# A change to a kernel

A Trainium2 kernel in raw Bass. Each change is traced through the code before it is run; then its result is given, and at the end why.

## The inputs

From the reference program:

~~~python
D_MODEL = 1024
BATCH = 1
SEQ = 512
DEPTH = 2
DEC_BATCH = 8
DEC_SEQ = 4
PAST_LEN = 2048
PAGE_SIZE = 128
N_A_LAYERS = DEPTH // 2
N_B_LAYERS = DEPTH - N_A_LAYERS
DN_HEADS = 6
DN_DK = 128
DN_DV = 128
DN_QK_W = DN_HEADS * DN_DK
DN_V_W = DN_HEADS * DN_DV
CONV_W = 4
CONV_CH = 2 * DN_QK_W + DN_V_W
DELTA_CHUNK = 64
MLA_HEADS = 6
Q_LORA = 384
KV_LORA = 256
QK_NOPE = 128
QK_ROPE = 64
V_HEAD = 128
MLA_SCALE = (QK_NOPE + QK_ROPE) ** -0.5
ROPE_THETA = 10000.0
Q_BLOCK = 128
MEM_TOKENS = 256
MEM_HEADS = 4
MEM_HD = 64
MEM_W = MEM_HEADS * MEM_HD
N_GROUPS = 4
EXP_PER_GROUP = 8
N_EXPERTS = N_GROUPS * EXP_PER_GROUP
TOP_K = 2
EXPERT_FF = 256
EPS = 1e-6
IN_A = CONV_CH + DN_V_W + 2 * DN_HEADS + MEM_W
OUT_A = DN_V_W + MEM_W
IN_B = Q_LORA + MEM_W
OUT_B = MLA_HEADS * V_HEAD + MEM_W
kernel_name = "yoco_gdn_mla_hmoe_decode_step"
F32 = jnp.float32
~~~

The reference program's inputs, by name, type and shape:

~~~text
x_prompt: float32 [1, 512, 1024]
x_sample: float32 [8, 4, 1024]
mem_prompt: float32 [1, 256, 1024]
state_delta: float32 [1, 8, 6, 128, 128]
cache_conv: float32 [1, 8, 3, 2304]
cache_kv_latent: float32 [160, 128, 256]
cache_k_rope: float32 [160, 128, 64]
cache_mem_k: float32 [2, 8, 256, 4, 64]
cache_mem_v: float32 [2, 8, 256, 4, 64]
page_table: int32 [8, 16]
g_mix: float32 [2, 1024]
g_ffn: float32 [2, 1024]
g_final: float32 [1024]
w_in_a: float32 [1, 1024, 3340]
conv_w: float32 [1, 4, 2304]
a_log: float32 [1, 6]
dt_bias: float32 [1, 6]
g_onorm: float32 [1, 128]
w_out_a: float32 [1, 1024, 1024]
g_kv_in: float32 [1024]
w_dkv: float32 [1024, 320]
g_kv_latent: float32 [256]
w_uk: float32 [256, 6, 128]
w_uv: float32 [256, 6, 128]
w_in_b: float32 [1, 1024, 640]
g_q: float32 [1, 384]
w_uq: float32 [1, 384, 1152]
w_out_b: float32 [1, 1024, 1024]
g_mem: float32 [2, 1024]
w_mem_k: float32 [2, 1024, 256]
w_mem_v: float32 [2, 1024, 256]
w_router_group: float32 [2, 1024, 4]
b_router_group: float32 [2, 4]
w_router_expert: float32 [2, 1024, 32]
b_router_expert: float32 [2, 32]
w_exp_gate: float32 [2, 32, 1024, 256]
w_exp_up: float32 [2, 32, 1024, 256]
w_exp_down: float32 [2, 32, 256, 1024]
~~~

## The kernel

This version passes the check below. Parts that the changes do not touch are left out, as marked.

~~~python
import itertools
from contextlib import ExitStack
import numpy as np
import concourse.bass as bass
from concourse import mybir
P = 128
F32 = mybir.dt.float32
I32 = mybir.dt.int32
U32 = mybir.dt.uint32
ALU = mybir.AluOpType
ACT = mybir.ActivationFunctionType
AX = mybir.AxisListType.X
D = 1024
DJ = D // P
SEQ, DB, DS = 512, 8, 4
NS = DB * DS
T = SEQ + NS
NC_P = SEQ // P
# ... lines 19 to 23 left out
QL, KL, RP = 384, 256, 64
NE, NG, EPG, FF = 32, 4, 8, 256
SLOTS = 64
EPS = 1e-6
BIG = 1e30
PAST = 2048
PAGE = 128
# ... lines 31 to 36 stand in the diff
    i, j = np.arange(P)[:, None], np.arange(P)[None, :]
    parts = {}
    parts["ident"] = (i == j)
    parts["upper"] = (i <= j)
    parts["lower_big"] = np.where(i > j, 0.0, BIG)
    parts["upper_neg"] = np.where(i <= j, 0.0, -BIG)
# ... lines 43 to 56 left out
    for name, f in (("cos", np.cos), ("sin", np.sin)):
        a = np.zeros((NCH * P, RP // 2), np.float32)
        a[:T] = f(ang)
        parts[name] = a.reshape(NCH, P, RP // 2).transpose(1, 0, 2).reshape(P, -1)
    parts["experts"] = np.broadcast_to(np.arange(NE)[None, :], (P, NE))
# ... lines 62 to 68 stand in the diff
    hq = np.arange(P)[:, None, None] % DS
    bb, tt = np.arange(DB)[None, :, None], np.arange(NS)[None, None, :]
    parts["new_keys"] = np.where((tt // DS == bb) & (tt % DS <= hq), 0.0, -BIG).reshape(P, -1)
    parts["same_row"] = (i % 32 == j % 32)
    parts["eighth"] = np.arange(P)[:, None] % 8
# ... lines 74 to 78 left out
    return at, np.ascontiguousarray(np.concatenate([np.asarray(a, np.float32) for a in parts.values()], 1))
# ... lines 80 to 82 left out
        self.eng, self.sem, self.n = eng, sem, 0
# ... lines 84 to 87 left out
def wait_after(eng, sem, value):
    if value > 0:
        eng.wait_ge(sem, value)
def build(nc, I, O, debug=()):
    ctx = ExitStack()
    with ctx:
# ... lines 94 to 96 left out
        def sem(name):
            s = nc.alloc_semaphore(name=name)
            stage_sems.append(s)
            return s
# ... lines 101 to 104 left out
        pp = [ctx.enter_context(nc.psum_tensor(f"pp{i}", [P, 1024], F32)) for i in range(4)]
        V, S, TE, G = nc.vector, nc.scalar, nc.tensor, nc.gpsimd
        consts = sb("consts", [P, CONSTS.shape[1]])
        def const(name):
            at, n = CONST_AT[name]
            return consts[:, at:at + n]
        ident, ones = const("ident"), const("ones")
        def bc(ap, axis, n):
            a = ap.unsqueeze(axis)
            shape = list(a.shape)
            shape[axis] = n
            return a.to_broadcast(shape)
# ... lines 117 to 128 left out
        def load(eng, slot, name, *pairs):
            for dst, src in pairs:
                eng.dma_start(dst, src).then_inc(s_ring[slot], 16)
# ... lines 132 to 137 left out
        def slot3(slot, n, j=DJ):
# ... lines 139 to 163 left out
        class Norm:
            def __init__(self, tag, src, rows, gain_to, where, kept_rows=None, sums=None):
# ... lines 166 to 173 left out
                self.squares, self.dve, self.root, self.scaled, self.turned, self.kept = (
                    sem(f"{tag}_{m}") for m in ("squares", "dve", "root", "scaled", "turned", "kept"))
# ... lines 176 to 194 left out
            def scale(self, dve, c):
                r = self.rows[c]
                if c >= self.nb:
                    dve.wait_ge(self.turned, c - self.nb + 1)
                V.tensor_scalar(self.xn[:r, c % self.nb, :], self.src[:r, c, :], self.ss[:r, c:c + 1], None, ALU.mult).then_inc(self.scaled, 1)
            def keep(self, dve, c):
                r = self.rows[c]
                dve.wait_ge(self.turned, c + 1)
                for g, dst in self.gain_to:
                    V.tensor_tensor(dst[:, :, offset(c):offset(c) + r], pp[c % 2][:].rearrange("p (j t) -> p j t", j=DJ)[:, :, :r],
                                    bc(gains[:, g, :], 2, r), ALU.mult).then_inc(self.kept, 1)
# ... lines 206 to 247 left out
        xs = nc.dram_tensor("normed_rows", (T, D), F32, kind="Internal").ap()
        ys = nc.dram_tensor("expert_rows", ((NE + OVER) * SLOTS, D), F32, kind="Internal").ap()
        over_rows = nc.dram_tensor("over_table", (P, 1), I32, kind="Internal").ap()
        over_tok = nc.dram_tensor("over_tokens", (OVER, SLOTS), I32, kind="Internal").ap()
# ... lines 252 to 270 left out
        s_mm, s_ev, s_tr, s_k, s_st, s_k0 = (sem(f"memkv_{m}") for m in ("product", "kept", "turned", "keys", "stored", "router_zeros"))
        with nc.Block() as block:
            @block.sync
            def _(sp):
# ... lines 275 to 299 left out
                for n in range(4):
                    l, m = divmod(n, 2)
                    sp.wait_ge(s_ev, n + 1)
                    for k, o in ((0, "mem_k_prompt"), (1, "mem_v_prompt")):
                        sp.dma_start(O[o][l, 0].rearrange("m h d -> m (h d)")[m * P:(m + 1) * P, :],
                                     kv[:, n, k * MEM:(k + 1) * MEM]).then_inc(s_st, 16)
                sp.wait_ge(s_st, 16 * 8)
# ... lines 307 to 398 left out
        IN = ctx.enter_context(ExitStack())
# ... lines 400 to 407 left out
        zero = sb("zero_rows", [SLOTS, D // 4], where=IN)
# ... lines 409 to 411 left out
        with nc.Block() as block:
            s_c, s_mm, s_raw, s_ch, s_sum, s_silu, s_tail, s_tr, s_tok, s_free, s_z, s_zk, s_st, s_zero, s_zrow, s_sq = (
                sem(f"in_{m}") for m in ("cache", "product", "raw", "chain", "summed", "silu", "tail", "turned", "rows", "slot_free", "z", "z_kept", "stored", "zeroed", "zero_row", "squares"))
            @block.sync
            def _(sp):
                sp.dma_start(cache_in[:], I["cache_conv"][0].rearrange("b r c -> (b r) c")).then_inc(s_c, 16)
                sp.wait_ge(s_zrow, 1)
                for q in range(4):
                    sp.dma_start(ys[NE * SLOTS:, q * 256:(q + 1) * 256].rearrange("(j s) d -> s j d", s=SLOTS), bc(zero[:], 1, OVER)).then_inc(s_st, 16)
                for n, (slot, name, a, b) in enumerate((((0, "v", 1536, Z0)), (1, "z", Z0, R0), (0, "rest", R0, R0 + NR))):
                    sp.wait_ge(s_free, n + 1)
                    load(sp, slot, name, (slot3(slot, b - a), w_in[:, :, a:b]))
                sp.wait_ge(s_tok, NT)
                sp.dma_start(O["cache_conv_prompt"][0, 0], cache_out[0:3, :]).then_inc(s_st, 16)
                sp.dma_start(O["cache_conv_sample"][0].rearrange("b r c -> (b r) c"), cache_out[3:27, :]).then_inc(s_st, 16)
                sp.wait_ge(s_st, 96)
            @block.gpsimd
            def _(pool):
                G.memset(zero[:], 0.0).then_inc(s_zrow, 1)
            @block.tensor
            def _(pe):
                def turn(n):
                    pe.wait_ge(s_silu, 2 * (n + 1))
# ... lines 435 to 441 left out
                for n in range(NT):
# ... lines 443 to 456 left out
                    if ct == 5:
                        pe.wait_ge(s_mm, n + 1)
                        pe.sem_inc(s_free, 1)
# ... lines 460 to 463 left out
                for c, r in enumerate(ROWS):
# ... lines 465 to 472 left out
                    ins.then_inc(s_z, 1)
# ... lines 474 to 479 left out
                ins.then_inc(s_z, 1)
                for pr in range(2):
# ... lines 482 to 485 left out
                    ins.then_inc(s_z, 1)
            @block.vector
            def _(dve):
# ... lines 489 to 492 left out
                for n in range(NT):
# ... lines 494 to 504 left out
                    dve.sem_inc(s_raw, 1)
# ... lines 506 to 517 left out
                dve.wait_ge(s_z, NCH + 1)
# ... lines 519 to 521 left out
                for pr in range(2):
                    dve.wait_ge(s_z, NCH + 2 + pr)
                    chain(V.tensor_copy(all_tokens(qmT[:, pr, :]), halves(pp[1 - pr])))
            @block.scalar
            def _(act):
# ... lines 527 to 552 left out
                for c, r in enumerate(ROWS):
                    act.wait_ge(s_z, c + 1)
# ... lines 555 to 580 left out
        with ExitStack() as cx:
# ... lines 582 to 584 left out
            s_a, s_d, s_t, s_k, s_g, s_n = (sem(f"prep_{m}") for m in ("act", "dve", "turned", "kept", "sums", "scaled"))
# ... lines 586 to 666 left out
        def delta_chunk(tag, c, r):
# ... lines 668 to 670 left out
            W = DN_H * r
# ... lines 672 to 675 left out
            s_pe, s_d, s_a, s_g = (sem(f"{tag}_{m}") for m in ("pe", "dve", "act", "pool"))
            return levels, upper, lower, tk, W, heads, ph, s_pe, s_d, s_a, s_g
        def delta_solve(tag, c, r, pe_tail, dve_tail, act_tail, sync_tail, pool_tail):
            levels, upper, lower, tk, W, heads, ph, s_pe, s_d, s_a, s_g = delta_chunk(tag, c, r)
# ... lines 680 to 790 left out
        with nc.Block() as block:
            @block.tensor
            def _(pe):
                def step(g, kind, c, lv=0):
# ... lines 795 to 876 left out
            def _(act):
                act.wait_ge(s_gs, 1)
                squares_at = itertools.count()
                def step(g, kind, c, lv=0):
                    at, xt, gt = (group(t[c % 2], g) for t in (AT2, XT2, GT2))
                    if kind == "ga":
                        act.wait_ge(d_G[g], c + 1)
                        act.activation(group(A, g), group(A, g), ACT.Exp, scale=-1.0).then_inc(d_exp[g], 1)
                        act.activation(gt, gt, ACT.Exp).then_inc(d_exp[g], 1)
                    elif kind == "at":
                        act.wait_ge(d_fill[g], NTH[kind, c])
                        act.activation(at, bank(0, g), ACT.Copy).then_inc(d_free[g], 1)
                    elif kind == "inv":
                        act.wait_ge(d_inv[g], NL * c + lv + 1)
                        if lv < NL - 1:
                            act.activation(group(X, g), bank(2, g), ACT.Copy).then_inc(d_X[g], 1)
                        act.activation(xt, bank(3, g), ACT.Copy).then_inc(d_XT[g], 1)
                    elif kind == "w":
                        act.wait_ge(d_fill[g], NTH[kind, c])
                        act.activation(group(w_rows, g), bank(0, g), ACT.Copy, scale=-1.0).then_inc(d_free[g], 1)
                    elif kind == "err":
                        act.wait_ge(d_fill[g], NTH[kind, c])
                        act.activation(group(e_rows, g), bank(0, g), ACT.Copy).then_inc(d_free[g], 1)
                    elif kind == "upd":
                        act.wait_ge(d_free[g], NTH["out", c])
                        for i in range(GH):
                            h = GH * g + i
                            wait_after(act, s_sq, next(squares_at))
                            act.activation(o_junk[:], rows_o[:, c, h * P:(h + 1) * P], ACT.Square, accum_out=gs[:, c, h:h + 1]).then_inc(s_sq, 1)
                both_lanes(step)
            @block.vector
            def _(dve):
# ... lines 909 to 911 left out
                def step(g, kind, c, lv=0):
                    d = chain[g]
                    hg = slice(GH * g, GH * (g + 1))
                    gt, xt, at = (group(t[c % 2], g) for t in (GT2, XT2, AT2))
                    A_, X_, Y_ = (group(t, g) for t in (A, X, Y))
                    b0 = bank(0, g)
                    orow = rows_o[:, c, GH * g * P:GH * (g + 1) * P].rearrange("p (h d) -> p h d", h=GH)
                    if kind == "off":
                        dve.wait_ge(d_off[g], NL * c + lv + 1)
                        V.copy_predicated(group(step_of[lv], g), level[lv], bank(1, g)).then_inc(d_Z[g], 1)
                        return
                    if kind == "init":
                        dve.wait_ge(d_A[g], c + 1)
                        wait_after(dve, d_off[g], NL * c)
                        d(V.tensor_tensor(X_, A_, masks["level1"], ALU.mult))
                        V.tensor_tensor(X_, X_, masks["ident"], ALU.add).then_inc(d_X0[g], 1)
                        dve.wait_ge(d_free[g], NTH["at", c])
                        d(V.tensor_tensor(xt, at, masks["level1T"], ALU.mult))
                        V.tensor_tensor(xt, xt, masks["ident"], ALU.add).then_inc(d_XT0[g], 1)
                        return
                    if kind in ("ga", "gb", "gc", "read", "out", "upd"):
                        dve.wait_ge(d_fill[g], NTH[kind, c])
                    if kind == "ga":
                        V.tensor_tensor(Y_, b0, bc(G_[:, c, hg], 2, P), ALU.subtract).then_inc(d_free[g], 1)
                        dve.wait_ge(d_free[g], NTH[kind, c])
                        d(V.scalar_tensor_tensor(A_, Y_, 0.0, masks["lower_big"], ALU.max, ALU.add))
                        V.scalar_tensor_tensor(gt, Y_, 0.0, masks["upper_neg"], ALU.min, ALU.add).then_inc(d_G[g], 1)
                    elif kind == "gb":
                        dve.wait_ge(d_exp[g], 2 * c + 1)
                        V.tensor_tensor(A_, A_, b0, ALU.mult).then_inc(d_free[g], 1)
                        dve.wait_ge(d_free[g], NTH[kind, c])
                        V.scalar_tensor_tensor(A_, A_, -1.0, bc(beta[:, c, hg], 2, P), ALU.mult, ALU.mult).then_inc(d_A[g], 1)
                    elif kind == "gc":
                        dve.wait_ge(d_exp[g], 2 * c + 2)
                        V.tensor_tensor(gt, gt, b0, ALU.mult).then_inc(d_free[g], 1)
                    elif kind == "read":
                        V.tensor_tensor(orow, b0, bc(eG[:, c, hg], 2, P), ALU.mult).then_inc(d_free[g], 1)
                    elif kind == "out":
                        V.tensor_tensor(orow, orow, b0, ALU.add).then_inc(d_free[g], 1)
                    elif kind == "upd":
                        for i in range(GH):
                            h = GH * g + i
                            ins = V.scalar_tensor_tensor(state[:, h, :], state[:, h, :], dec[:, c, h:h + 1], b0[:, i, :], ALU.mult, ALU.add)
                        ins.then_inc(d_free[g], 1)
# ... lines 956 to 968 left out
        def s_sync(sp, s_pe, s_d, s_a, s_g, n_lv):
            sp.dma_start(O["state_delta_prompt"][0, 0].rearrange("h k v -> k h v"), state[:]).then_inc(s_state, 16)
            B = 12 + 3 * n_lv
# ... lines 972 to 984 left out
        def store_s(sp, h, s_d, B):
            sp.wait_ge(s_d, B + 4 * (h + 1))
            sp.dma_start(O["state_delta_sample"][0, :, h].rearrange("b k v -> k b v"), sS[h % SB]).then_inc(s_sout[h % SB], 16)
        def s_pe_tail(pe, s_pe, s_d, s_a, s_g, n_lv):
            B = 12 + 3 * n_lv
            def first(h):
                k, o = h % 2, (h % 2) * 512
# ... lines 992 to 998 stand in the diff
                        TE.matmul(pp[2][NS:2 * NS, o:o + P], XT[0:NS, h, 0:NS], Vb[0:NS, h, :], start=False, stop=False)
                ins.then_inc(s_first, 1)
# ... lines 1001 to 1006 stand in the diff
                ins.then_inc(s_second, 1)
            pe.wait_ge(s_g, 3)
            first(0)
            for h in range(DN_H):
# ... lines 1011 to 1027 left out
        def s_pool_tail(pool, s_g):
# ... lines 1029 to 1031 left out
            for h in range(DN_H):
# ... lines 1033 to 1035 left out
                G.tensor_tensor(qwm[:, k, :, 0:NS], bc(qkT[:, h, SEQ:T], 1, DB), rowm, ALU.mult).then_inc(s_qw, 1)
                G.tensor_tensor(qwm[:, k, :, NS:2 * NS], bc(wts[:, h, :], 1, DB), rowm, ALU.mult).then_inc(s_qw, 1)
                if h >= 2:
                    pool.wait_ge(s_second, h - 1)
                G.tensor_tensor(km[k], bc(Kd[0:NS, h, :], 1, DB), bc(const("col_of")[0:NS, :], 2, P), ALU.mult).then_inc(s_km, 1)
# ... lines 1041 to 1057 left out
        with nc.Block() as block:
            s_a, s_d, s_g, s_t, s_k = (sem(f"gate_{m}") for m in ("act", "dve", "gated", "turned", "kept"))
            @block.scalar
            def _(act):
                act.wait_ge(s_d, 1)
                act.activation(gs[:], gs[:], ACT.Sqrt).then_inc(s_a, 1)
                for n in range(DN_H):
                    act.wait_ge(s_t, n + 1)
                    act.activation(mergedT[:, n, 0:SEQ], pp[n % 2][:, 0:SEQ], ACT.Copy)
                    act.activation(mergedT[:, n, SEQ:T], pp[n % 2][:, 512:512 + NS], ACT.Copy).then_inc(s_k, 1)
            @block.vector
            def _(dve):
                d = Chain(dve, s_d)
                d(V.tensor_scalar(gs[:], gs[:], 1.0 / P, EPS, ALU.mult, ALU.add))
                dve.wait_ge(s_a, 1)
# ... lines 1073 to 1079 left out
            def _(pe):
                for n in range(DN_H):
# ... lines 1082 to 1086 left out
                    TE.transpose(pp[n % 2][:, 512:512 + NS], rows_o[0:NS, NC_P, n * P:(n + 1) * P], ident[0:NS, 0:NS]).then_inc(s_t, 1)
        def memory_attention(l, qmT, mkc, mvc, KT, pr, prT, Zq, stat):
            s_in, s_s, s_m, s_x, s_p, s_t, s_e, s_o, s_k, s_kt, s_kk, s_z, s_d = (
                sem(f"mem{l}_{m}") for m in ("cache_in", "scores", "max", "exp", "probs", "turned", "turned_kept", "out", "merged",
                                             "keys_turned", "keys_kept", "queries", "dve"))
            scale = MHD ** -0.5
            with nc.Block() as block:
                @block.sync
                def _(sp):
                    for dst, src in ((mkc, I["cache_mem_k"]), (mvc, I["cache_mem_v"])):
                        for m in range(2):
                            sp.dma_start(dst[:, :, m, :], src[l].rearrange("b m h d -> m b (h d)")[m * P:(m + 1) * P]).then_inc(s_in, 16)
                @block.tensor
                def _(pe):
                    def scores(c):
                        if c == NC_P:
                            pe.wait_ge(s_kk, 4)
                            pe.wait_ge(s_z, 1)
# ... lines 1105 to 1117 left out
                    def turn(c):
# ... lines 1119 to 1126 left out
                        ins.then_inc(s_t, 1)
# ... lines 1128 to 1168 left out
                def _(act):
                    def exp(c):
                        act.wait_ge(s_m, c + 1)
                        act.wait_ge(s_s, c + 1)
                        if c >= 2:
                            act.wait_ge(s_t, c - 1)
# ... lines 1175 to 1180 left out
                    for c in range(NCH):
# ... lines 1182 to 1184 left out
                        act.wait_ge(s_t, c + 1)
# ... lines 1186 to 1195 left out
                def _(dve):
                    d = Chain(dve, s_d)
                    def maxima(c):
# ... lines 1199 to 1202 left out
                        dve.sem_inc(s_m, 1)
# ... lines 1204 to 1222 left out
                    ins.then_inc(s_z, 1)
# ... lines 1224 to 1290 left out
        DEEP = 5
        STEP = 2 * DEEP
        def experts(l, halves, prefetch=None):
            ME = ExitStack()
            with ME:
                def mb(name, shape, dt=F32):
                    return sb(f"{name}{l}", shape, dt, where=ME)
# ... lines 1298 to 1303 left out
                        got.append(v if len(shape) == 2 else v.rearrange("p (a b) -> p a b", a=shape[1]))
                        at += n
                    return got
                xn = mb("scaled_rows", [P, NCH, D])
                lg = mb("logits", [P, NCH, NG + NE])
# ... lines 1309 to 1314 stand in the diff
                n_i = mb("n_over_int", [P, 1], I32)
                gw = I["w_exp_gate"][l].rearrange("e (p j) n -> e p (j n)", p=P)
                uw = I["w_exp_up"][l].rearrange("e (p j) n -> e p (j n)", p=P)
                dw = I["w_exp_down"][l].rearrange("e (p j) n -> e p (j n)", p=P)
                class Lane:
                    def __init__(self, tag, deep, two, outs, row_step):
# ... lines 1321 to 1324 left out
                        self.st = [sem(f"{tag}_stored{k}") for k in range(outs)]
                        self.turned, self.gu, self.sg, self.h, self.ht, self.hT, self.xT, self.dn, self.y, self.order = (
                            sem(f"{tag}_{m}") for m in ("turned", "gate_up", "silu", "hidden", "hidden_turned", "hidden_T", "tile_T", "down", "out", "order"))
                main = Lane(f"moe{l}", DEEP, 2, DEEP, 16)
                over = Lane(f"over{l}", 1, 1, 1, 16 * SLOTS)
# ... lines 1330 to 1350 left out
                s_lg, s_xs = sem(f"route{l}_logits"), sem(f"route{l}_rows_stored")
                norm_transposed(f"normf{l}", x, ROWS, [(G_FFN + l, uT)], kept_rows=xn, sync_extra=weights_in_ring, on_chunk=chunk_logits, sums=x_sums,
                                rows_out=xs, rows_stored=s_xs)
                route_at = itertools.accumulate([0, 160, 160, 160, 160, 288, 60])
                oh1, oh2, rank, w2, tb, sc = (kept[:, o:o + n * k].rearrange("p (a b) -> p a b", a=n) for o, n, k in zip(
# ... lines 1356 to 1362 stand in the diff
                steps = {}
                def choose(dve, d):
                    gb4 = small[:, 12 + 36 * l:48 + 36 * l]
                    d(V.tensor_scalar(real, const("rows"), float(NS), None, ALU.is_lt))
# ... lines 1367 to 1392 left out
                        d(V.tensor_tensor(on, oh, bc(const("token"), 2, NE), ALU.mult))
# ... lines 1394 to 1396 left out
                    dve.wait_ge(s_r, 1)
                    for k, (oh, r, hot) in enumerate(((oh1, r1, hot1), (oh2, r2, hot2))):
                        d(V.tensor_tensor(w2, oh, pp[0][:, 0:NE * NCH].rearrange("p (c n) -> p c n", n=NE), ALU.mult))
                        d(V.tensor_reduce(r, w2, AX, ALU.add))
                        d(V.tensor_tensor(hot, bc(const("slots"), 1, NCH), bc(r, 2, SLOTS), ALU.is_equal))
                        steps[f"slots{k}"] = d.n
# ... lines 1403 to 1409 stand in the diff
                    for c in range(NC_P):
                        ins = TE.matmul(pp[0][:, NE * (c + 1):NE * NCH].rearrange("p (c n) -> p c n", n=NE), ones, bc(w1[:, c, :], 1, NC_P - c),
                                        start=False, stop=(c == NC_P - 1))
                    for c in range(NCH):
                        ins = TE.matmul(pp[1][:, 0:NE], ones, w1[:, c, :], start=(c == 0), stop=(c == NCH - 1))
                    ins.then_inc(s_r, 1)
# ... lines 1416 to 1419 left out
                    ins.then_inc(s_r, 1)
                def gate_exps(act):
                    act.wait_ge(s_d, steps["gates"])
                    act.activation(ge2, ge2, ACT.Exp).then_inc(s_a, 1)
                    act.activation(t, t, ACT.Exp).then_inc(s_a, 1)
                def make_gates(dve, d):
                    dve.wait_ge(s_a, 2)
# ... lines 1427 to 1446 left out
                    d(V.tensor_tensor(tmp, sel, const("experts"), ALU.mult))
# ... lines 1448 to 1451 left out
                    d(V.tensor_scalar(A, const("experts"), float(SLOTS), None, ALU.mult))
# ... lines 1453 to 1464 left out
                xg = xn[0:SLOTS, 0:DEEP, :]
                bufs = in_uT(*[[P, DJ, SLOTS]] * 2, *[[P, P]] * 4, *[[P, 2, SLOTS]] * 2, *[[P, D // 2]] * DEEP)
                xT, sg, hh, hT = (bufs[2 * n:2 * n + 2] for n in range(4))
                yr = bufs[8:]
                def credits(pe, dve, act, s):
                    if pe is not None:
                        pe.sem_inc(s.turned, s.deep)
                        pe.sem_inc(s.dn, s.deep)
                        pe.sem_inc(s.gu, s.deep)
                    if dve is not None:
                        dve.sem_inc(s.h, s.two)
                        dve.sem_inc(s.xT, 1)
# ... lines 1477 to 1484 stand in the diff
                    sp.wait_ge(s.dn, e + 1)
                    fetch_down(sp, s, k % s.deep, expert)
                def turn(pe, s, e, k, n):
                    pe.wait_ge(s.x[k % s.deep], s.row_step * (n + 1))
                    pe.wait_ge(s.xT, e + 1)
                    xv = xg[:, k % s.deep, :].rearrange("t (p j) -> t j p", j=DJ)
                    pe.sem_inc(s.order, 1)
                    for j in range(DJ):
                        ins = TE.transpose(pp[3][:, j * SLOTS:(j + 1) * SLOTS], xv[:, j, :], ident[:SLOTS, :SLOTS])
                    ins.then_inc(s.turned, 1)
# ... lines 1495 to 1507 left out
                def turn_hidden(pe, s, e, k):
# ... lines 1509 to 1511 left out
                    pe.sem_inc(s.order, 1)
# ... lines 1513 to 1523 left out
                def keep_tile(dve, s, e, k):
                    b = k % s.two
                    dve.wait_ge(s.turned, e + 1 + s.deep)
# ... lines 1527 to 1533 left out
                def keep_hidden(dve, s, e, k):
                    b = k % s.two
                    dve.wait_ge(s.ht, e + 1)
                    V.tensor_copy(hT[b][:], pp[1][:, 0:2 * SLOTS].rearrange("p (j t) -> p j t", j=2)).then_inc(s.hT, 1)
                def silu(act, s, e, k):
                    b = k % s.two
# ... lines 1540 to 1550 stand in the diff
                with nc.Block() as block:
                    @block.vector
                    def _(dve):
                        def step(e, k, last=False):
                            keep_hidden(dve, main, e - 1, (k - 1) % STEP)
                            if not last:
                                keep_tile(dve, main, e + 1, (k + 1) % STEP)
                            hidden(dve, main, e, k)
# ... lines 1559 to 1578 left out
                    def _(sp):
                        loops = (NE - DEEP) // STEP
                        with sp.Fori(0, loops) as i:
                            for k in range(DEEP, DEEP + STEP):
                                e = i * STEP + k
                                fetch(sp, main, e, k % STEP, bass.ds(e, 1))
                        for e in range(DEEP + loops * STEP, NE):
                            fetch(sp, main, e, e % STEP, slice(e, e + 1))
                        sp.wait_ge(s_d, steps["over"])
                        sp.dma_start(over_rows, over_i[:]).then_inc(s_z, 16)
# ... lines 1589 to 1599 stand in the diff
                    def _(pe):
                        def step(e, k, n, n_last, n_next):
                            gate_up(pe, main, e, k, n, 0)
                            turn_hidden(pe, main, e - 1, (k - 1) % STEP)
                            if n_next is not None:
                                turn(pe, main, e + 1, (k + 1) % STEP, n_next)
                            gate_up(pe, main, e, k, n, 1)
                            down(pe, main, e - 1, (k - 1) % STEP, n_last)
# ... lines 1608 to 1613 left out
                        with pe.Fori(0, loops) as i:
                            for k in range(1, 1 + STEP):
                                step(i * STEP + k, k % STEP, i * 2 + k // DEEP, i * 2 + (k - 1) // DEEP, i * 2 + (k + 1) // DEEP)
                        for e in rest:
                            step(e, e % STEP, e // DEEP, (e - 1) // DEEP, (e + 1) // DEEP if e + 1 < NE else None)
                        turn_hidden(pe, main, NE - 1, (NE - 1) % STEP)
# ... lines 1620 to 1639 stand in the diff
                        return (yr[1 + 2 * k][:, 0:NCH * SLOTS].rearrange("p (c n) -> p c n", c=NCH),
                                yr[2 + 2 * k][:, 0:NCH * (OVER + 1)].rearrange("p (c n) -> p c n", c=NCH))
                    def count(eng):
                        return eng.value_load(n_i[0:1, 0:1], min_val=0, max_val=OVER)
                    @block.sync
                    def _(sp):
                        n = count(sp)
                        with sp.If(n > 0):
                            sp.wait_ge(s_ot, 3)
                            sp.dma_start(over_tok, over_tok_i[:]).then_inc(s_z, 16)
                            sp.wait_ge(s_z, 32)
                            with sp.Fori(0, n) as j:
                                expert = sp.value_load(over_rows[bass.ds(j, 1), 0:1], min_val=0, max_val=NE - 1)
                                sp.wait_ge(over.turned, j + 1)
                                fetch(sp, over, j, 0, bass.ds(expert, 1))
                                for r in range(SLOTS):
                                    token = sp.value_load(over_tok[bass.ds(j, 1), r:r + 1], min_val=0, max_val=T - 1)
                                    sp.dma_start(xg[r:r + 1, 0, :], xs[bass.ds(token, 1), :]).then_inc(over.x[0], 16)
                    @block.tensor
                    def _(pe):
                        n = count(pe)
                        credits(pe, None, None, over)
                        with pe.If(n > 0):
                            pe.wait_ge(s_ot, 1)
# ... lines 1664 to 1667 left out
                            ins.then_inc(s_ot, 1)
# ... lines 1669 to 1675 left out
                    def _(dve):
                        n = count(dve)
                        credits(None, dve, None, over)
                        with dve.If(n > 0):
                            d = Chain(dve, s_od)
                            for k, p in enumerate((p1, p2)):
# ... lines 1682 to 1684 left out
                                d(V.scalar_tensor_tensor(lt, t, -float(SLOTS), p, ALU.mult, ALU.add))
                                d(V.tensor_scalar(lt, lt, float(1 - SLOTS * (NE - 1)), None, ALU.add))
                                d(V.tensor_tensor(hot, bc(const("slots"), 1, NCH), bc(lt, 2, SLOTS), ALU.is_equal))
                                d(V.tensor_tensor(tile[:, :, 0:OVER], tile[:, :, 0:OVER], tile[:, :, 1:OVER + 1], ALU.subtract))
# ... lines 1689 to 1695 stand in the diff
                                keep_hidden(dve, over, j, 0)
                    @block.scalar
# ... lines 1698 to 1707 stand in the diff
                s_y, s_c = [sem(f"gather{l}_{n}") for n in range(2 * NCH)], sem(f"combine{l}")
                s_sq = sem(f"x_squares{l}")
                combined.append(s_c)
                with nc.Block() as block:
# ... lines 1712 to 1721 left out
                    def _(pool):
                        for n in range(2 * NCH):
                            c, k = divmod(n, 2)
                            r = ROWS[c]
                            pool.indirect_dma_start(parts[n][:r, :], None, ys, bass.IndirectOffsetOnAxis(idx[:r, c, 2 + k:3 + k], 0)).then_inc(s_y[n], 16)
# ... lines 1727 to 1736 left out
        W_KV = KL + RP
# ... lines 1738 to 1775 left out
        with ExitStack() as cx:
# ... lines 1777 to 1780 left out
            tmp = sb("rope_tmp", [P, NCH, RP // 2], where=cx)
            st = sb("rms1", [P, 2, NCH], where=cx)
# ... lines 1783 to 1786 left out
            s_w, s_m, s_q, s_d, s_a, s_c, s_t, s_k, s_st, s_v, s_qm, s_i = (
                sem(f"kv_{m}") for m in ("weights", "product", "cq_product", "dve", "act", "copied", "turned", "kept", "stored", "uv", "queries", "small"))
            with nc.Block() as block:
                @block.sync
                def _(sp):
# ... lines 1792 to 1799 left out
                    sp.dma_start(O["kv_latent_prompt"][0].rearrange("(c p) n -> p c n", p=P), c_tok[:, 0:NC_P, :]).then_inc(s_st, 16)
                    sp.dma_start(O["kv_latent_sample"].rearrange("b t n -> (b t) n"), c_tok[0:NS, NC_P, :]).then_inc(s_st, 16)
                    sp.dma_start(O["k_rope_prompt"][0].rearrange("(c p) n -> p c n", p=P), kr_tok[:, 0:NC_P, :]).then_inc(s_st, 16)
                    sp.dma_start(O["k_rope_sample"].rearrange("b t n -> (b t) n"), kr_tok[0:NS, NC_P, :]).then_inc(s_st, 16)
                    sp.wait_ge(s_st, 64)
# ... lines 1805 to 1889 left out
        with ExitStack() as cx:
# ... lines 1891 to 1895 left out
            s_w, s_n, s_nk, s_r, s_rk, s_d, s_u, s_uk, s_l, s_lk, s_t, s_tk = (
# ... lines 1897 to 1995 left out
        with ExitStack() as cx:
            pr = [sb(f"pr{k}", [P, SEQ], where=cx) for k in range(2)]
            prT = [sb(f"prT{k}", [P, NC_P, P], where=cx) for k in range(2)]
            st = sb("attn_stat", [P, 4, DN_H * NC_P], where=cx)
            units = [(h, i) for h in range(DN_H) for i in range(NC_P)]
            s_s, s_m, s_x, s_p, s_t, s_e, s_o, s_k, s_d = (sem(f"attn_{m}") for m in ("scores", "max", "exp", "probs", "turned", "turned_kept", "out", "kept", "dve"))
            with nc.Block() as block:
# ... lines 2003 to 2063 left out
                def keep(dve, n):
                    h, i = units[n]
                    dve.wait_ge(s_o, n + 1)
                    o = (n % 2) * 512
                    V.tensor_copy(q_latT[:, h, :, i * P:(i + 1) * P], pp[2][:, o:o + 2 * P].rearrange("p (a t) -> p a t", a=2)).then_inc(s_k, 1)
# ... lines 2069 to 2097 left out
        with ExitStack() as cx:
# ... lines 2099 to 2102 left out
            st = sb("samples_stat", [P, 7, DB], where=cx)
# ... lines 2104 to 2108 left out
            outs = [ring[k][:, E8 * W_KV:E8 * W_KV + DB // 2 * KL].rearrange("p (i c) -> p i c", c=KL) for k in range(2)]
# ... lines 2110 to 2122 left out
            with nc.Block() as block:
# ... lines 2124 to 2209 left out
                def _(act):
                    def keep(b, groups):
                        for g in groups:
                            n = b * NGR + g
                            act.wait_ge(s_tr, n + 1)
                            if g == 0 and b >= 1:
                                act.wait_ge(s_s, b)
                            _, m, dst = group(b, g)
                            act.activation(dst, key_bank[n % NKB][0:m, :], ACT.Copy).then_inc(s_ea, 1)
# ... lines 2219 to 2235 left out
                def _(dve):
                    d = Chain(dve, s_d)
                    def keep(b, groups):
                        for g in groups:
                            n = b * NGR + g
                            dve.wait_ge(s_tr, n + 1)
                            if g == 1 and b >= 1:
                                dve.wait_ge(s_s, b)
                            _, m, dst = group(b, g)
                            V.tensor_copy(dst, key_bank[n % NKB][0:m, :]).then_inc(s_ed, 1)
# ... lines 2246 to 2328 left out
        with ExitStack() as cx:
# ... lines 2330 to 2332 left out
            s_g, s_r, s_d, s_y, s_o = (sem(f"final_{m}") for m in ("gain", "root", "dve", "rows", "stored"))
# ... lines 2334 to 2381 left out
~~~

## The check

Each version is built for the chip and then run in the instruction-level simulator with its race detector on. The run must end, and the outputs must be finite and agree with the reference within bounds. A version can fail by a data race, a semaphore race, a deadlock, NaN or inf, wrong values, a read of memory that it has not written, or a refusal by the build. The simulator fills memory that was never written with NaN and refuses most reads of bytes that still belong to an earlier tile. The race detector takes semaphore waits and drains, with what follows from them, as order. Queue order serves between TensorE's matmuls and transposes, except in the row-tile case below; on another engine it does not order a compute instruction's write after an earlier compute instruction's read, whatever the distance. It also counts as data races, when nothing orders them, two engines on one PSUM bank and 32-partition quadrant, reads included; two matmuls from different row tiles of one tiling mode into one bank and quadrant; and two Pool instructions in which different Q7 cores both read or both write the same 16 partitions, the cores being counted from each operand's start partition. A wait on an engine's compute instruction covers its earlier compute instructions. Most reads of SBUF or PSUM bytes last written under another tensor's name are refused, padding included.

## Change 1, to the kernel above

~~~diff
--- before.py
+++ after.py
@@ -31,6 +31,8 @@
 NPG = PAST // PAGE
 MLA_SCALE = (P + RP) ** -0.5
 OVER = 2 * T // SLOTS
+NO_ROW = 1024
+NO_OUT = 8192
 ROWS = [P] * NC_P + [NS]
 LEVELS = [1, 2, 4, 8, 16, 32, 64]
 def shape_constants():
@@ -62,7 +64,9 @@
     parts["rows"] = np.arange(P)[:, None]
     parts["slots"] = np.broadcast_to(np.arange(SLOTS)[None, :] + 1, (P, SLOTS))
     token = np.arange(P)[:, None] + P * np.arange(NCH)[None, :]
-    parts["token"] = np.where(token < T, token, 0)
+    parts["token"] = np.where(token < T, token - NO_ROW, 0)
+    parts["slot"] = np.arange(P)[:, None] % SLOTS
+    parts["half_row"] = 2 * (np.arange(P)[:, None] % SLOTS) + np.arange(P)[:, None] // SLOTS - NO_OUT
     parts["over_at"] = np.broadcast_to(SLOTS * (NE + np.arange(OVER + 1))[None, :], (P, OVER + 1))
     parts["first_of_4"] = np.broadcast_to(NG - np.arange(NG)[None, :], (P, NG))
     parts["first_of_32"] = np.broadcast_to(NE - np.arange(NE)[None, :], (P, NE))
@@ -992,7 +996,8 @@
                 pe.wait_ge(s_sin[h % SB], 16 * (h // SB + 1))
                 pe.wait_ge(s_qw, 2 * (h + 1))
                 if h >= 2:
-                    pe.wait_ge(s_d, B + 4 * (h - 1))
+                    pe.wait_ge(s_d, B + 4 * (h - 2) + 2)
+                    pe.wait_ge(s_a, 4 + h - 2)
                 for b in range(DB):
                     ins = TE.matmul(pp[2][0:2 * NS, o:o + P], qwm[:, k, b, :], sS[h % SB][:, b, :], start=(b == 0), stop=(b == DB - 1))
                     if b == 0:
@@ -1001,6 +1006,8 @@
             def second(h):
                 pe.wait_ge(s_a, 4 + h)
                 pe.wait_ge(s_km, h + 1)
+                if h >= 2:
+                    pe.wait_ge(s_d, B + 4 * (h - 1))
                 TE.matmul(pp[3][0:NS, (h % 2) * 512:(h % 2) * 512 + P], GT[0:NS, h, 0:NS], e[0:NS, h, :], start=True, stop=True)
                 for b in range(DB):
                     ins = TE.matmul(pp[h % 2][:, b * P:(b + 1) * P], km[h % 2][:, b, :], e[0:NS, h, :], start=True, stop=True)
@@ -1309,6 +1316,7 @@
                 gate = mb("gates", [P, 2, NCH])
                 idx = mb("row_index", [P, NCH, 4], I32)
                 tok_i = mb("token_of_slot", [SLOTS, NE], I32)
+                out_i = mb("row_of_slot", [P, NE], I32)
                 over_i = mb("over_int", [P, 1], I32)
                 over_tok_i = mb("token_of_over_slot", [OVER, SLOTS], I32)
                 kept = mb("route_kept", [P, 1008])
@@ -1356,7 +1364,7 @@
                     route_at, (NCH, NCH, NCH, NCH, 9, 12), (NE, NE, NE, NE, NE, NCH)))
                 ge2 = kept[:, 988:1008].rearrange("p (a b) -> p a b", a=NCH)
                 w1, em, on1, on2, hot1, hot2, ge, real = in_uT(*[[P, NCH, NE]] * 4, *[[P, NCH, SLOTS]] * 2, [P, NCH, NG], [P, 1])
-                s_d, s_a, s_r, s_t, s_z, s_ot = (sem(f"route{l}_{m}") for m in ("dve", "act", "ranks", "tokens", "table", "over_tokens"))
+                s_d, s_a, s_r, s_t, s_z, s_ot, s_pad = (sem(f"route{l}_{m}") for m in ("dve", "act", "ranks", "tokens", "table", "over_tokens", "pads_zeroed"))
                 gl, el = lg[:, :, 0:NG], lg[:, :, NG:]
                 gmax, gval, v1, v2, m1, t, r1, r2, a1, lt, p1, p2 = (sc[:, k, :] for k in range(12))
                 cnt, no, oin, ob, A, Bt, sel, tmp, ov = (tb[:, k, :] for k in range(9))
@@ -1403,7 +1411,11 @@
                     d(V.tensor_copy(rank, pp[0][:, 0:NE * NCH].rearrange("p (c n) -> p c n", n=NE)))
                     d(V.tensor_copy(cnt, pp[1][:, 0:NE]))
                     dve.wait_ge(s_r, 2)
-                    V.tensor_copy(tok_i[:], pp[3][0:SLOTS, 0:NE]).then_inc(s_t, 1)
+                    V.tensor_scalar(tok_i[:], pp[3][0:SLOTS, 0:NE], float(NO_ROW), None, ALU.add).then_inc(s_t, 1)
+                    d(V.tensor_scalar(sel, const("experts"), float(2 * SLOTS), const("half_row"), ALU.mult, ALU.add))
+                    d(V.tensor_scalar(tmp, cnt, const("slot"), None, ALU.is_gt))
+                    d(V.tensor_tensor(sel, sel, tmp, ALU.mult))
+                    V.tensor_scalar(out_i[:], sel, float(NO_OUT), None, ALU.add).then_inc(s_t, 1)
                 def rank_tokens(pe):
                     pe.wait_ge(s_d, steps["chosen"])
                     TE.matmul(pp[0][:, 0:NE * NCH], const("upper"), w1.rearrange("p c n -> p (c n)"), start=True, stop=False)
@@ -1477,8 +1489,6 @@
                         dve.sem_inc(s.hT, 1)
                     if act is not None:
                         act.sem_inc(s.y, 1)
-                        for st in s.st:
-                            act.sem_inc(st, 32)
                 def fetch(sp, s, e, k, expert):
                     sp.wait_ge(s.gu, e + 1)
                     fetch_gate_up(sp, s, k % s.deep, expert)
@@ -1540,11 +1550,12 @@
                     act.wait_ge(s.gu, e + 1 + s.deep)
                     act.wait_ge(s.h, e + 1)
                     act.activation(sg[b][:], pp[0][:, b * 512:b * 512 + P], ACT.Silu).then_inc(s.sg, 1)
-                def store(act, s, e, k, n, dst):
+                def keep_out(act, s, e, k):
                     b = k % s.outs
                     act.wait_ge(s.dn, e + 1 + s.deep)
-                    act.wait_ge(s.st[b], 32 * n + 32)
                     act.activation(yr[b][:], pp[2][:, 0:512], ACT.Copy).then_inc(s.y, 1)
+                def store(act, s, e, k, dst):
+                    b = k % s.outs
                     act.wait_ge(s.y, e + 2)
                     for q in range(2):
                         act.dma_start(dst[:, q * 512:(q + 1) * 512], yr[b][q * SLOTS:(q + 1) * SLOTS, :]).then_inc(s.st[b], 16)
@@ -1589,11 +1600,29 @@
                         sp.wait_ge(s_z, 16)
                     @block.gpsimd
                     def _(pool):
+                        def gather(e):
+                            pool.wait_ge(main.turned, e + 1)
+                            pool.indirect_dma_start(xg[:, e % DEEP, :], None, xs, bass.IndirectOffsetOnAxis(tok_i[:, e:e + 1], 0),
+                                                    bounds_check=T - 1, oob_is_err=False).then_inc(main.x[e % DEEP], 16)
+                        def scatter(e):
+                            pool.wait_ge(main.y, e + 2)
+                            pool.indirect_dma_start(ys.rearrange("r (q d) -> (r q) d", q=2), bass.IndirectOffsetOnAxis(out_i[:, e:e + 1], 0), yr[e % DEEP][:], None,
+                                                    bounds_check=2 * (NE + OVER) * SLOTS - 1, oob_is_err=False).then_inc(main.st[e % DEEP], 16)
+                        G.memset(xn[NS:SLOTS, NC_P, :], 0.0).then_inc(s_pad, 1)
+                        pool.wait_ge(s_pad, 1)
                         pool.wait_ge(s_xs, 16 * NCH)
                         pool.wait_ge(s_t, 1)
-                        for e in range(NE):
-                            pool.wait_ge(main.turned, e + 1)
-                            pool.indirect_dma_start(xg[:, e % DEEP, :], None, xs, bass.IndirectOffsetOnAxis(tok_i[:, e:e + 1], 0)).then_inc(main.x[e % DEEP], 16)
+                        for e in range(DEEP):
+                            gather(e)
+                        pool.wait_ge(s_t, 2)
+                        for e in range(DEEP, NE):
+                            gather(e)
+                            if e >= DEEP + 2:
+                                scatter(e - DEEP - 2)
+                        for e in range(NE - DEEP - 2, NE):
+                            scatter(e)
+                        for b in range(DEEP):
+                            pool.wait_ge(main.st[b], 16 + 16 * (-(-(NE - b) // DEEP)))
                     loops = (NE - 2) // STEP
                     rest = range(1 + loops * STEP, NE)
                     @block.tensor
@@ -1620,20 +1649,16 @@
                         down(pe, main, NE - 1, (NE - 1) % STEP, (NE - 1) // DEEP)
                     @block.scalar
                     def _(act):
-                        def step(e, k, n):
-                            silu(act, main, e, k)
-                            store(act, main, e - 1, (k - 1) % STEP, n, ys[bass.ds((e - 1) * SLOTS, SLOTS), :])
+                        def keep(e):
+                            wait_after(act, main.st[e % DEEP], 16 * (e // DEEP))
+                            keep_out(act, main, e, e)
                         credits(None, None, act, main)
                         gate_exps(act)
                         silu(act, main, 0, 0)
-                        with act.Fori(0, loops) as i:
-                            for k in range(1, 1 + STEP):
-                                step(i * STEP + k, k % STEP, i * 2 + (k - 1) // DEEP)
-                        for e in rest:
-                            step(e, e % STEP, (e - 1) // DEEP)
-                        store(act, main, NE - 1, (NE - 1) % STEP, (NE - 1) // DEEP, ys[bass.ds((NE - 1) * SLOTS, SLOTS), :])
-                        for b in range(DEEP):
-                            act.wait_ge(main.st[b], 32 + 32 * (-(-(NE - b) // DEEP)))
+                        for e in range(1, NE):
+                            silu(act, main, e, e)
+                            keep(e - 1)
+                        keep(NE - 1)
                 with nc.Block() as block:
                     s_od = sem(f"over{l}_dve")
                     def over_hot(k):
@@ -1689,7 +1714,7 @@
                                 d(V.tensor_tensor(tile[:, :, 0:OVER], tile[:, :, 0:OVER], bc(const("token"), 2, OVER), ALU.mult))
                             dve.sem_inc(s_ot, 1)
                             dve.wait_ge(s_ot, 2)
-                            V.tensor_copy(over_tok_i[:], pp[1][0:OVER, 0:SLOTS]).then_inc(s_ot, 1)
+                            V.tensor_scalar(over_tok_i[:], pp[1][0:OVER, 0:SLOTS], float(NO_ROW), float(T - 1), ALU.add, ALU.min).then_inc(s_ot, 1)
                             with dve.Fori(0, n) as j:
                                 keep_tile(dve, over, j, 0)
                                 hidden(dve, over, j, 0)
@@ -1698,10 +1723,13 @@
                     def _(act):
                         n = count(act)
                         credits(None, None, act, over)
+                        act.sem_inc(over.st[0], 32)
                         with act.If(n > 0):
                             with act.Fori(0, n) as j:
                                 silu(act, over, j, 0)
-                                store(act, over, j, 0, j, ys[bass.ds(j * SLOTS + NE * SLOTS, SLOTS), :])
+                                act.wait_ge(over.st[0], j * 32 + 32)
+                                keep_out(act, over, j, 0)
+                                store(act, over, j, 0, ys[bass.ds(j * SLOTS + NE * SLOTS, SLOTS), :])
                                 act.wait_ge(over.st[0], j * 32 + 64)
                 parts = [slots[2 + n // 6][:, (n % 6) * D:(n % 6 + 1) * D] for n in range(2 * NCH)]
                 junk = slots[3][:, 4 * D:6 * D].rearrange("p (k d) -> p k d", k=2)
~~~

### Trace

1. The hunks in order.
 - Constants: NO_ROW 1024 and NO_OUT 8192 are added. "token" becomes token - 1024. "slot" and "half_row" are new [128,1] columns.
 - Sample delta tail: `first(h)` waits for `B + 4*(h-2) + 2` and `s_a` at `4 + h - 2`. The old `B + 4*(h-1)` wait moves to `second(h)`. PSUM pp[0..3] are touched.
 - `out_i` [P, NE] int32 is new, and so is semaphore `s_pad`.
 - DVE: `tok_i` adds 1024, and `sel`, `tmp`, `out_i` are computed with a second increment of `s_t`.
 - `credits`: the increments of each `st` by 32 are removed.
 - `store` splits into `keep_out` and `store`, and the `st` wait is gone from both.
 - Pool: memset of xn[32:64, 4], bounds-checked gathers, new indirect scatters of yr into ys, and final waits on `main.st`.
 - ACT: static loop with `keep(e)`; its own final `main.st` waits are removed.
 - Overflow: `over_tok_i` adds 1024 and takes min with 543. ACT credits `over.st[0]` by 32 and waits before `keep_out`.

2. Gather indices. Is an empty slot distinguishable from token 0? A slot holding token 0 sums to -1024, giving 0 after the add. Token 543 gives -481 + 1024 = 543. An empty slot gives 1024, above `bounds_check=T - 1` = 543, so its row is skipped. All are small integers, exact in fp32.

3. Skipped rows: what do they hold? xg is `xn[0:SLOTS, 0:DEEP, :]`, 64 partitions by 5 chunks. Chunks 0 to 3 have rows 0:64 kept by the norm; chunk 4 has only 32 (ROWS[4] = NS). `G.memset(xn[NS:SLOTS, NC_P, :], 0.0)` fills rows 32 to 63, and `pool.wait_ge(s_pad, 1)` precedes the gathers. The old reads of xn by the rows_out DMAs are covered by `pool.wait_ge(s_xs, 16 * NCH)`. Finite bytes everywhere, under the xn name.

4. Scatter indices. yr[b] is [128, 512], with partition p = q*64 + s, as the overflow store's `yr[b][q * SLOTS:(q + 1) * SLOTS, :]` confirms. The viewed row of ys is 2*(64e + s) + q = 128e + 2s + q. The code gives 128e + 2*(p%64) + p//64 - 8192, then multiplies by cnt > slot and adds 8192. For e=31, p=127 with a full slot: 3968 + 126 + 1 = 4095, right. For an empty one: 8192, above 2*(32+17)*64 - 1 = 6271, hence skipped. `cnt` comes from a ones matmul, so every partition has it.

5. DVE order. `sel` and `tmp` are written through `d(...)`, and the last op reads `sel` after the chained product. The `out_i` op is unchained, and `sel` is rewritten later. The printed `make_gates` goes on with other chained ops, but the first later write of `sel` is in left-out lines 1427 to 1446; that point cannot be fully closed here. The first `s_t` increment is earlier on the same DVE queue than the second, so Pool's waits for 1 and 2 each mean one thing.

6. Scatter against keep. `credits` still does `act.sem_inc(s.y, 1)`. `keep(e)` adds 1, so y = e + 2 after it, and `pool.wait_ge(main.y, e + 2)` holds the scatter until yr[e%5] is written. Is yr[e%5] overwritten before its scatter ends? `wait_after(act, main.st[e % DEEP], 16 * (e // DEEP))`: keep(4) has value 0 and waits for nothing. keep(5) waits for 16 on st[0], which only scatter(0) supplies. keep(31) waits for 96 on st[1], from scatters 1, 6, 11, 16, 21, 26. These numbers assume that `main.st` starts at zero, and they close the reuse.

7. Cycle inside the steady loop? scatter(0) is issued after gather(7), which needs turned >= 8: 5 credits plus turns 0, 1, 2. Turn 2 sits in PE step 1, far before keep(5). gather(31), before scatter(24), needs turned >= 32, so turns 0 to 26. Those lie before step 26 and need no output keep later than about 24; keep(24) needs scatter(19), issued after gather(26). No cycle appears. After gather(31) the tail scatters 25 to 31 each wait for y = e + 2, and keep(31) needs only scatter(26), earlier on the Pool queue.

8. Final Pool waits: `pool.wait_ge(main.st[b], 16 + 16 * (-(-(NE - b) // DEEP)))`. For b=0, ceil(32/5) = 7, so the wait is for 128. The scatters into st[0] are e = 0, 5, 10, 15, 20, 25, 30: seven, each with `.then_inc(main.st[e % DEEP], 16)`, total 112. For b=1, e = 1 to 31 in fives: seven, 112 against 128. For b=2, ceil(30/5) = 6: 96 against 112. b=3 and b=4 match b=2.

9. Does a credit supply the missing 16? The old constants were 32 of credit plus two 16-increments per store, so `32 + 32 * count` was exact. This diff removes `for st in s.st: act.sem_inc(st, 32)` from `credits`. The only credit put back is `act.sem_inc(over.st[0], 32)`, on the other lane's semaphore. The ACT part of the main block has only `credits(None, None, act, main)`, which now touches `s.y` alone. `store(act, over, ...)` increments `over.st[0]`, not main's. A hidden credit of 16 would also make the step 6 wait one scatter too lax, so the printed ACT waits agree with zero credit. The Trainium skill states that a DMA's full completion is the counted increment, 16 here, so skipped rows add nothing. Pool stays at 112 < 128 for ever and the block never ends.

10. Overflow lane: st[0] credit 32, wait j*32 + 32, two stores of 16 each, final wait j*32 + 64. For j=0: 32, then 64 reached. It balances. `over_tok_i` for an empty slot is min(1024, 543) = 543, within the value_load bound.

11. Sample tail: `first(h)` for h=2 waits for s_d at B + 2 and s_a at 4, and `second(2)` waits for s_d at B + 4. Whether DVE's second step of head h-2 is the last reader of that half of pp[2] lies in left-out lines. The later wait on s_d protects pp[h%2] and pp[3] before `second`. Nothing printed shows a conflict.

12. Weighing. The open points of steps 5 and 11 are only possible faults. Step 8 is certain on every schedule: five semaphores are each awaited 16 above everything that can increment them. The run should stall on Pool at the end of the first expert block.

Verdict before the run: it deadlocks (chance of passing: 4 in 100).

### Result

The version deadlocked.

~~~text
DeadlockException: Deadlock detected!
simulate(): machine quiescent with 5 timeline(s) still parked — deadlock:
  The program has branches, so an instruction said to be still to come may never run.
  Core 0: PL is stuck at I-5664 (EventSemaphore, just after kernel.py:1609): moe0_stored0 (Sem117) is 112 and must be >= 128. Everything found on this core that adds to it has run; PL I-5656 (DMACopy, kernel.py:1609) is the last in program order.
  Core 0: DVE is stuck at I-6442 (EventSemaphore, just before kernel.py:1668): barrier_Pool_Activation_PE_DVE_SP_release (Sem97) is 0 and must be >= 1. PL I-6447 (EventSemaphore) would add 4, but comes 5 instructions after I-5664, where PL is stuck; 17 more instructions would add to it.
  Core 0: PE is stuck at I-6440 (EventSemaphore, just before kernel.py:1668): barrier_Pool_Activation_PE_DVE_SP_release (Sem97) is 0 and must be >= 1. PL I-6447 (EventSemaphore) would add 4, but comes 5 instructions after I-5664, where PL is stuck; 17 more instructions would add to it.
  Core 0: ACT is stuck at I-6438 (EventSemaphore, just before kernel.py:1668): barrier_Pool_Activation_PE_DVE_SP_release (Sem97) is 0 and must be >= 1. PL I-6447 (EventSemaphore) would add 4, but comes 5 instructions after I-5664, where PL is stuck; 17 more instructions would add to it.
  Core 0: SP is stuck at I-6444 (EventSemaphore, just before kernel.py:1668): barrier_Pool_Activation_PE_DVE_SP_release (Sem97) is 0 and must be >= 1. PL I-6447 (EventSemaphore) would add 4, but comes 5 instructions after I-5664, where PL is stuck; 17 more instructions would add to it.
~~~

## Trying a fix

Steps 8 and 9 found it. PL, just after kernel.py:1609, needs `moe0_stored0` >= 128 but has 112: seven scatters of 16. The added Pool wait keeps a base of 16, while the change removed the `main.st` credits. Only that base must go; restoring a credit would loosen `keep`.

~~~diff
--- before.py
+++ after.py
@@ -1623,5 +1623,5 @@
                             scatter(e)
                         for b in range(DEEP):
-                            pool.wait_ge(main.st[b], 16 + 16 * (-(-(NE - b) // DEEP)))
+                            pool.wait_ge(main.st[b], 16 * (-(-(NE - b) // DEEP)))
                     loops = (NE - 2) // STEP
                     rest = range(1 + loops * STEP, NE)
~~~

The waits become 112 for slots 0 and 1 and 96 for slots 2 to 4, exactly seven and six scatters of 16, so Pool leaves the block only after every scatter has landed. The overflow lane keeps its own credit of 32 and balances. The remaining risk is a fault that the deadlock hid, such as wrong values in the combine. The printed arithmetic of both index tables holds, so a pass is likely. Chance of passing: 87 in 100.

The patched version passed the check.

The pass confirms that the deadlock is gone and that nothing it hid fails the check; a chip was not tried. The patch cures the fault: each final wait now equals its buffer's increments, and still covers every scatter. The one line serves all five buffers, and the overflow lane balances already. The pass does not prove that no later reader could meet the `ys` rows that skipped entries leave unwritten.

## Why change 1 failed

A wait must not exceed the sum of everything that can increment its semaphore. The rule comes from the code, and the message confirms the sum for buffer 0. Before the change, the initial credit and the offset of the final wait were equal, so the drain could end. A chip would hang too, as the Trainium skill's page on debugging hangs lists unsatisfiable semaphore waits as a cause.

The trace in hindsight. The forecast was right, and by the real cause: steps 8 and 9 decided it, and both hold. The result also settles that skipped rows do not change the increment in this run, and it bears out step 7, since every scatter into buffer 0 was issued and completed. Steps 5 and 11 rested on left-out lines; the patched version keeps those lines of the change and passes, so neither is a fault that the check reports. The trace never asked about the `ys` rows that skipped scatter entries leave unwritten; the patched version adds no fill for them and passes, so this check needs none.

To carry over. When a change removes a semaphore's initial credit or moves its stores to another engine, recompute every wait on that semaphore, the final drain included, from the remaining increments per buffer. When a bounds-checked scatter replaces full stores, also ask whether anything reads the skipped rows.
